# A change to a kernel

A Trainium2 kernel in Tile. Each change is traced through the code before it is run; then its result is given, and at the end why.

## The inputs

From the reference program:

~~~python
D_MODEL = 2048
BATCH = 1
SEQ = 256
DEPTH = 1
HEAD_DIM = 64
N_HEADS_SWA = 16
N_KV_SWA = 2
N_HEADS_FOX = 16
WINDOW = 128
BLOCK = 128
D_FF = 5632
CONV_WIDTH = 3
EPS = 1e-6
D_SWA = N_HEADS_SWA * HEAD_DIM
D_KV_SWA = N_KV_SWA * HEAD_DIM
D_FOX = N_HEADS_FOX * HEAD_DIM
D_MIX = D_SWA + D_FOX
D_IN = D_SWA + 2 * D_KV_SWA + 3 * D_FOX + N_HEADS_FOX
kernel_name = "hymba_swa_sink_fox_alibi_convffn"
_drawn_inputs = setup_inputs
def setup_inputs(seed: int = 0) -> dict:
    key = jax.random.key(seed)
    ks = jax.random.split(key, 17)
    f32 = jnp.float32
    nrm = lambda k, shape, s: jax.random.normal(k, shape, f32) * s
    gain = lambda k, n: 1.0 + 0.05 * jax.random.normal(k, (DEPTH, n), f32)
    return {
        "x": jax.random.normal(ks[0], (BATCH, SEQ, D_MODEL), f32),
        "pre_mix_g": gain(ks[1], D_MODEL),
        "w_in": nrm(ks[2], (DEPTH, D_MODEL, D_IN), D_MODEL ** -0.5),
        "b_forget": 2.0 + 0.5 * jax.random.normal(ks[3], (DEPTH, N_HEADS_FOX), f32),
        "sinks": nrm(ks[4], (DEPTH, N_HEADS_SWA), 1.0),
        "grp_swa_g": gain(ks[5], D_SWA),
        "grp_fox_g": gain(ks[6], D_FOX),
        "w_out": nrm(ks[7], (DEPTH, D_MIX, D_MODEL), D_MIX ** -0.5),
        "post_mix_g": gain(ks[8], D_MODEL),
        "pre_ffn_g": gain(ks[9], D_MODEL),
        "w_up": nrm(ks[10], (DEPTH, D_MODEL, 2 * D_FF), D_MODEL ** -0.5),
        "conv_w": nrm(ks[11], (DEPTH, CONV_WIDTH, 2 * D_FF), CONV_WIDTH ** -0.5),
        "conv_b": nrm(ks[12], (DEPTH, 2 * D_FF), 0.02),
        "w_down": nrm(ks[13], (DEPTH, D_FF, D_MODEL), D_FF ** -0.5),
        "post_ffn_g": gain(ks[14], D_MODEL),
    }
def setup_inputs(seed=0):
    import zlib
    import numpy as np
    out = dict(_drawn_inputs(seed))
    spreads = {}
    factors = {'conv_b': 3.541}
    for name, (base, spread) in spreads.items():
        noise = np.random.default_rng([zlib.crc32(name.encode()), seed]).standard_normal(out[name].shape)
        drawn = base * np.exp(spread * noise) if base else spread * noise
        out[name] = __import__('jax').numpy.asarray(drawn.astype(out[name].dtype))
    for name, factor in factors.items():
        out[name] = (out[name] * factor).astype(out[name].dtype)
    return out
~~~

## The kernel

This version passes the check below. Parts that the changes do not touch are left out, as marked.

~~~python
from contextlib import ExitStack
import concourse.bass as bass
import concourse.tile as tile
from concourse import mybir
from concourse._compat import with_exitstack
from concourse.masks import make_identity
F32 = mybir.dt.float32
F32R = mybir.dt.float32r
BF16 = mybir.dt.bfloat16
AF = mybir.ActivationFunctionType
ALU = mybir.AluOpType
AX = mybir.AxisListType
PSUM = bass.MemoryType.PSUM
DRAM = bass.MemoryType.DRAM
P = 128
S = 256
D = 2048
DFF = 5632
H = 16
KT = D // P
EPS = 1e-6
NEG = -1e30
FHALF = 22
HOLD = 3
FAST = (0, 2, 4, 6)
@with_exitstack
def hybrid_layer(ctx: ExitStack, tc: tile.TileContext, x, pre_mix_g, w_in, b_forget, sinks,
# ... lines 28 to 31 left out
    xf, of = x[0], out[0]
    w_in, w_out, w_up, w_down = w_in[0], w_out[0], w_up[0], w_down[0]
    conv_w = conv_w[0]
    const = ctx.enter_context(tc.tile_pool(name="const", bufs=1))
    main = ctx.enter_context(tc.tile_pool(name="main", bufs=1))
    wp = ctx.enter_context(tc.tile_pool(name="wp", bufs=4))
    small = ctx.enter_context(tc.tile_pool(name="small", bufs=4))
    ps = ctx.enter_context(tc.tile_pool(name="ps", bufs=1, space=PSUM))
    ctx.enter_context(tc.manual_schedule(engines={mybir.EngineType.PE}))
    def bank(tag="acc"):
        return ps.tile([P, 512], F32, tag=tag, bufs=4, name="bank_" + tag)
    now, todo = [0], {}
    def tick():
        now[0] += 1
        for f in todo.pop(now[0], []):
            f()
    def later(n, f):
        todo.setdefault(now[0] + n, []).append(f)
    UNIT = 1024
    WB = 5
    def w_load(src, a, c, pin=False):
        raw = wp.tile([P, UNIT], F32, tag="raw", bufs=5, name="raw")
        i = sp.dma_start(raw[:, :a * c].rearrange("p (a c) -> p a c", a=a), src)
        if pin:
            tc.keep_in_program_order(i)
        return raw, a, c
    LOW = 56
    def w_parts(n, keep=None, still=False):
        if keep and keep[0] is None:
            return keep[1]
        if keep:
            return [keep[0].tile([P, UNIT], F32R, tag="h" + x, bufs=keep[1], name="w" + x)[:, :n]
                    for x in ("hi", "lo")]
        hi = wp.tile([P, UNIT], F32R, tag="whi", bufs=WB, name="whi")
        lo = wp.tile([P, UNIT + 128], F32R, tag="wlo", bufs=WB, name="wlo")
        c = LOW if still else 0
        return [hi[:, :n], lo[:, c:c + n]]
    def w_high(unit, keep=None, still=False):
        raw, a, c = unit
        n = a * c
        hi, lo = w_parts(n, keep, still)
        act.copy(hi, raw[:, :n])
        def low():
            dve.tensor_tensor(lo, raw[:, :n], hi.bitcast(F32), op=ALU.subtract)
        return [x.rearrange("p (a c) -> p a c", a=a) for x in (hi, lo)], low
    def w_split(unit, pin=False, keep=None, begun=None, between=None, still=False):
        raw, a, c = unit
        n = a * c
# ... lines 80 to 92 left out
    def w_unit(src, a, c, keep=None):
        return w_split(w_load(src, a, c), keep=keep)
    def w_rows(w, k0, a, c0, c):
        return w[k0 * P:(k0 + a) * P, c0:c0 + c].rearrange("(a p) c -> p a c", p=P)
    ident = const.tile([P, P], F32, tag="ident", name="ident")
    make_identity(nc, ident)
    ones = const.tile([P, P], F32, tag="ones", name="ones")
    pool.memset(ones, 1.0)
    mhalf = const.tile([P, 1], F32, tag="mhalf", name="mhalf")
    pool.memset(mhalf, -0.5)
    const.tile([P, 120], F32, tag="room", name="room_c")
    small.tile([P, 112], F32, tag="room", bufs=1, name="room_s")
    gpre = const.tile([16, P], F32, tag="gpre", name="gpre")
    act.dma_start(gpre, pre_mix_g.rearrange("o (a p) -> (o a) p", p=P))
    x_in = main.tile([P, 2, D], F32, tag="x", name="x_in")
    xv = xf.rearrange("(t p) c -> p t c", p=P)
    first = [[], []]
    head = wp.tile([P, UNIT], F32, tag="raw", bufs=5, name="raw")
    for i in range(2):
        cs = slice(i * 256, (i + 1) * 256)
        tc.keep_in_program_order(sp.dma_start(x_in[:, :, cs], xv[:, :, cs]))
        tc.keep_in_program_order(
            sp.dma_start(head[:, i * 512:(i + 1) * 512].rearrange("p (a c) -> p a c", a=2),
                         w_rows(w_in, i * 2, 2, 1024, 256)))
    first[0].append((head, 4, 256))
    first[1].append(w_load(w_rows(w_in, 0, 4, 0, 256), 4, 256, True))
    def first_load(c):
        cs = slice(c * 512, (c + 1) * 512)
        tc.keep_in_program_order(sp.dma_start(x_in[:, :, cs], xv[:, :, cs]))
        for i, c0 in enumerate((1024, 0)):
            first[i].append(w_load(w_rows(w_in, c * 4, 4, c0, 256), 4, 256, True))
    first_load(1)
    junk = const.tile([P, 512], BF16, tag="junk", bufs=1, name="junk")
    dve.memset(junk, 0.0)
    warm = bank()
    def warm_up(n):
        for i in range(n):
            pe.matmul(warm, junk[:, 0:P], junk, start=True, stop=True)
    warm_up(6)
    gcol = const.tile([P, 48], F32, tag="gcol", name="gcol")
    gb = bank("att")
    pe.transpose(gb[:, :16], gpre, ident[:16, :16])
    act.copy(gcol[:, 0:16], gb[:, :16])
    def rstd_of(ssq, n, out_tag):
        v = small.tile([P, 1], F32, tag="rv", name="rv")
        dve.tensor_scalar(v, ssq, 1.0 / n, EPS, op0=ALU.mult, op1=ALU.add)
        r = small.tile([P, 1], F32, tag=out_tag, bufs=2, name=out_tag)
        pool.tensor_tensor(r, v, mhalf, op=ALU.pow)
        return r
    hT = main.tile([P, KT, 512], F32R, tag="hT", name="hT")
    def to_T(srcs, t0, n, g0, pin=False):
        for part in range(2):
            for kt, tb in srcs:
                hi = hT[:, kt, t0:t0 + n]
                gk = gcol[:, g0 + kt:g0 + kt + 1]
                if part == 0:
                    i = act.activation(hi, tb, AF.Copy, scale=gk)
                else:
                    i = dve.scalar_tensor_tensor(hT[:, kt, 256 + t0:256 + t0 + n], tb, gk,
                                                 hi.bitcast(F32), op0=ALU.mult, op1=ALU.subtract)
                if pin:
                    tc.keep_in_program_order(i)
    def diag_of(r):
        dg = small.tile([P, P], F32, tag="diag", bufs=2, name="diag")
        dve.tensor_scalar(dg, ident, r, None, op0=ALU.mult)
        return dg
    def row_of(dgs, bk):
        for t, dg in enumerate(dgs):
            pe.matmul(bk[:, t * P:(t + 1) * P], ones, dg, start=True, stop=True)
        return bk[:, 0:256]
    def unit_T(parts, u, banks, ticks=True, halves=False):
        hi, lo = parts
        def high(a):
            kt = u * 4 + a
            for m, b in enumerate(banks):
                pe.matmul(b, hi[:, a, m * P:(m + 1) * P], hT[:, kt, :], start=(kt == 0),
                          stop=(kt == KT - 1))
        def low(a):
            for m, b in enumerate(banks):
                pe.matmul(b[:, 256:512], lo[:, a, m * P:(m + 1) * P],
                          hT[:, u * 4 + a, 0:256], start=False, stop=False)
        high(0)
        high(1)
        if halves:
            low(0)
            low(1)
        high(2)
        if ticks:
            tick()
        for a in range(2 if halves else 0, 4):
            low(a)
        high(3)
        if ticks:
            tick()
    def proj_T(w, c0, banks):
        for v in (0, 2):
            parts = [w_split(w_load(w_rows(w, u * 4, 4, c0, 256), 4, 256), still=True)
                     for u in (v, v + 1)]
            steps = [(u, a) for u in range(2) for a in range(4)]
            def high(u, a):
                kt = (v + u) * 4 + a
                for m, b in enumerate(banks):
                    pe.matmul(b, parts[u][0][:, a, m * P:(m + 1) * P], hT[:, kt, :],
                              start=(kt == 0), stop=(kt == KT - 1))
            def low(u, a):
                for m, b in enumerate(banks):
                    pe.matmul(b[:, 256:512], parts[u][1][:, a, m * P:(m + 1) * P],
                              hT[:, (v + u) * 4 + a, 0:256], start=False, stop=False)
            for n, (u, a) in enumerate(steps[:-1]):
                high(u, a)
                if n in (2, 5):
                    tick()
            for n, (u, a) in enumerate(steps):
                low(u, a)
                if n == 4:
                    tick()
            high(*steps[-1])
            tick()
    def proj_T4(w, c0, banks):
        parts = {}
        def get(*us):
            for u in us:
                parts[u] = w_split(w_load(w_rows(w, u * 4, 4, c0, 256), 4, 256), still=True)
        def high(kt):
            u, a = divmod(kt, 4)
            for m, b in enumerate(banks):
                pe.matmul(b, parts[u][0][:, a, m * P:(m + 1) * P], hT[:, kt, :],
                          start=(kt == 0), stop=(kt == KT - 1))
        def low(kt):
            u, a = divmod(kt, 4)
            for m, b in enumerate(banks):
                pe.matmul(b[:, 256:512], parts[u][1][:, a, m * P:(m + 1) * P],
                          hT[:, kt, 0:256], start=False, stop=False)
        get(0, 1)
        for kt in range(8):
            high(kt)
        for kt in range(8):
            low(kt)
        tick()
        get(2, 3)
        for kt in range(8, 16):
            low(kt)
        for kt in range(8, 16):
            high(kt)
    def mm3(b, lhs, t, hi, lo, cols, first, last):
        h, l = lhs[:, t * P:(t + 1) * P], lhs[:, 256 + t * P:256 + (t + 1) * P]
        for i, (a, r) in enumerate(((h, hi), (h, lo), (l, hi))):
            pe.matmul(b, a, r[:, cols], start=(first and i == 0), stop=(last and i == 2))
    def split(hi, lo, src):
        act.copy(hi, src)
        dve.tensor_tensor(lo, src, hi.bitcast(F32), op=ALU.subtract)
    with tc.tile_pool(name="mixp", bufs=1) as mp:
        oT = [mp.tile([P, 512], F32R, tag="oT", bufs=16, name=f"oT{j}") for j in range(16)]
        sqs = mp.tile([P, 2, S], F32, tag="sqs", name="sqs")
        att = tc.tile_pool(name="att", bufs=1)
        ap = att.__enter__()
        rpre, dpre = [], []
        sqx = [small.tile([P, 4], F32, tag=f"sqx{t}", bufs=1, name=f"sqx{t}") for t in range(2)]
        def x_part(c, k2s, tag="att"):
            srcs = []
            for k2 in k2s:
                for j in range(2):
                    if tag == "acc" or j == 0:
                        tb = bank(tag)
                    kt = c * 4 + k2 * 2 + j
                    for t in range(2):
                        pe.transpose(tb[:, j * 256 + t * P:j * 256 + (t + 1) * P],
                                     x_in[:, t, kt * P:(kt + 1) * P], ident)
                    srcs.append((kt, tb[:, j * 256:(j + 1) * 256]))
            to_T(srcs, 0, 256, 0, True)
        squares = [(c, t) for c in range(4) for t in range(2)]
        def x_square(n):
            for _ in range(n):
                c, t = squares.pop(0)
                tc.keep_in_program_order(
                    act.activation(junk, x_in[:, t, c * 512:(c + 1) * 512], AF.Square,
                                   accum_out=sqx[t][:, c:c + 1]))
        scr = main.tile([P, 2 * D], F32, tag="y", name="scr")
        rowk, rowq, dist, u0, u1 = (scr[:, i * 256:(i + 1) * 256] for i in range(5))
        rot = [0]
        def scratch():
            rot[0] += 1
            i = 6 + rot[0] % 10
            return scr[:, i * 256:(i + 1) * 256]
        def rows_pre():
            rb = row_of(dpre, bank("att"))
            dve.tensor_copy(rowk, rb)
            act.activation(rowq, rb, AF.Copy, scale=0.125)
        begun = w_parts(UNIT, still=True)
        tc.keep_in_program_order(dve.tensor_copy(begun[0][:, 0:512], head[:, 0:512]))
        x_part(0, (0,), "acc")
        bkv = [bank("att"), bank("att")]
        bq0 = [bank(), bank()]
        for u in range(4):
            if u:
                parts = w_split(first[0][u], True, still=True)
            else:
                parts = w_split(first[0][u], True, begun=begun,
                                between=lambda: x_part(0, (1,), "acc"))
            if u < 2:
                first_load(u + 2)
            unit_T(parts, u, bkv, False, u == 0)
            if u:
                x_square((2, 3, 2)[u - 1])
            parts = w_split(first[1][u], True, still=True)
            if u == 0:
                x_square(1)
            if u < 3:
                x_part(u + 1, (0, 1))
            else:
                for t in range(2):
                    st = small.tile([P, 1], F32, tag="st", name="st")
                    dve.tensor_reduce(st, sqx[t], axis=AX.X, op=ALU.add)
                    rpre.append(rstd_of(st, D, f"rpre{t}"))
                    dpre.append(diag_of(rpre[t]))
                later(2, rows_pre)
            unit_T(parts, u, bq0)
        gst = const.tile([32, P], F32, tag="gst", name="gst")
        sp.dma_start(gst[0:16, :], pre_ffn_g.rearrange("o (a p) -> (o a) p", p=P))
        sp.dma_start(gst[16:24, :], grp_swa_g.rearrange("o (a p) -> (o a) p", p=P))
        sp.dma_start(gst[24:32, :], grp_fox_g.rearrange("o (a p) -> (o a) p", p=P))
        bfb = const.tile([P, H], F32, tag="bfb", name="bfb")
        sp.dma_start(bfb, b_forget[0].partition_broadcast(P))
        snk = const.tile([P, H], F32, tag="snk", name="snk")
        sp.dma_start(snk, sinks[0].partition_broadcast(P))
        nsnk = const.tile([P, H], F32, tag="nsnk", name="nsnk")
        pool.tensor_scalar(nsnk, snk, -1.0, None, op0=ALU.mult)
        def gains():
            gb2 = bank("att")
            pe.transpose(gb2[:, :32], gst, ident[:32, :32])
            dve.tensor_copy(gcol[:, 16:48], gb2[:, :32])
        later(5, gains)
        pool.iota(dist, pattern=[[-1, 256]], base=P, channel_multiplier=1,
                  allow_small_or_imprecise_dtypes=True)
        pool.affine_select(out=dist, in_=dist, compare_op=ALU.is_ge, fill=-NEG, base=P,
                           pattern=[[-1, 256]], channel_multiplier=1)
        pool.affine_select(out=dist, in_=dist, compare_op=ALU.is_ge, fill=-NEG, base=-1,
                           pattern=[[1, 256]], channel_multiplier=-1)
        for u, base in ((u0, 0), (u1, -P)):
            pool.memset(u, 1.0)
            pool.affine_select(out=u, in_=u, compare_op=ALU.is_ge, fill=0.0, base=base,
                               pattern=[[1, 256]], channel_multiplier=-1)
        vpa = ap.tile([P, 2, 2, P], F32R, tag="vpa", name="vpa")
        vpb = main.tile([P, 2, 2, 8, P], F32R, tag="x", name="vpb")
        NK = 3
        keys = ap.tile([P, 2 * NK, S], F32R, tag="keys", name="keys")
        khi, klo = ([keys[:, i + n, :] for i in range(NK)] for n in (0, NK))
        halves = slice(0, 64), slice(64, 128)
        c_dram = tc.dram_tile([H, S], F32, name="c_dram")
        def evac_sum(b, dst, row):
            c = scratch()
            act.copy(c, b[:, 256:512])
            dve.tensor_tensor(dst, b[:, 0:256], c, op=ALU.add)
            pool.tensor_tensor(dst, dst, row, op=ALU.mult)
        def q_pair(b):
            q = scratch()
            evac_sum(b, q, rowq)
            qh = ap.tile([P, 256], F32R, tag="qh", bufs=6, name="qh")
            ql = ap.tile([P, 256], F32R, tag="ql", bufs=6, name="ql")
            split(qh, ql, q)
            return qh, ql
        def k_pair(b, i):
            k = scratch()
            evac_sum(b, k, rowk)
            split(khi[i], klo[i], k)
        tiles = (1, slice(0, 256)), (0, slice(256, 384))
        def attend(j, q, ki, values, table, h0, sink, at, shared=False):
            qh, ql = q
            kh, kl = khi[ki], klo[ki]
            st = {}
            def scores():
                p = st["p"]
                sb = [bank("att") for _ in range(2)]
                passes = ((qh, kh), (ql, kh), (qh, kl))
                for cs, t, nk in ((slice(0, 256), 1, 256), (slice(256, 384), 0, P)):
                    for n, (a, b) in enumerate(passes):
                        for e, r in enumerate(halves):
                            pe.matmul(sb[e][:, cs], a[r, t * P:(t + 1) * P], b[r, 0:nk],
                                      start=(n == 0), stop=(n == 2))
                nm = small.tile([P, 2, 2], F32, tag="nm", name="nm")
                for t, cs in tiles:
                    for e in range(2):
                        dve.tensor_tensor_reduce(
                            p[:, e, cs], sb[e][:, cs], p[:, e, cs], -1.0,
                            nsnk[:, h0 + e:h0 + e + 1] if sink else -NEG,
                            ALU.add, ALU.min, nm[:, t, e:e + 1])
                rs = small.tile([P, 2, 2], F32, tag="rs", name="rs")
                if sink:
                    es = small.tile([P, 2, 2], F32, tag="es", name="es")
                    sk = snk[:, h0:h0 + 2].unsqueeze(1).to_broadcast([P, 2, 2])
                    dve.tensor_tensor(es, nm, sk, op=ALU.add)
                    act.activation(es, es, AF.Exp)
                for t, cs in tiles:
                    for e in range(2):
                        act.activation(p[:, e, cs], p[:, e, cs], AF.Exp, bias=nm[:, t, e:e + 1],
                                       scale=-1.0, accum_out=rs[:, t, e:e + 1])
                if sink:
                    dve.tensor_tensor(rs, rs, es, op=ALU.add)
                dve.reciprocal(rs, rs)
                for t, cs in tiles:
                    for e in range(2):
                        dve.tensor_scalar(p[:, e, cs], p[:, e, cs], rs[:, t, e:e + 1], None,
                                          op0=ALU.mult)
            def transposes():
                p = st["p"]
                st["h"] = ap.tile([P, 2, 384], F32R, tag="ph", name="ph")
                st["l"] = ap.tile([P, 2, 384], F32R, tag="pl", name="pl")
                for e in range(2):
                    pb = bank("att")
                    for i, c in enumerate((256, 0, P)):
                        pe.transpose(pb[:, i * P:(i + 1) * P], p[:, e, c:c + P], ident)
                    split(st["h"][:, e, :], st["l"][:, e, :], pb[:, :384])
            def weighted():
                ph, pl = st["h"], st["l"]
                o = bank("att")
                ov = o.rearrange("p (e q) -> p e q", e=2)
                first, second = slice(0, 256), slice(256, 384)
                if shared:
                    for n, p in enumerate((ph, pl)):
                        pe.matmul(ov, values(0), p[:, :, first], start=(n == 0), stop=False)
                    for n, p in enumerate((ph, pl)):
                        pe.matmul(ov[:, :, P:256], values(1), p[:, :, second], start=False,
                                  stop=(n == 1))
                    low = ap.tile([64, 2, 256], F32, tag="olow", name="olow")
                    act.copy(low, ov[64:128])
                    s = scratch()
                    for e, r in enumerate(halves):
                        dve.tensor_tensor(s[r, :], ov[0:64, e, :], low[:, e, :], op=ALU.add)
                    return [(slice(0, P), s)]
                passes = ((0, ph), (1, ph), (0, pl))
                for n, (hl, p) in enumerate(passes):
                    pe.matmul(ov, values(hl, 0), p[:, :, first], start=(n == 0), stop=False)
                for n, (hl, p) in enumerate(passes):
                    pe.matmul(ov[:, :, P:256], values(hl, 1), p[:, :, second], start=False,
                              stop=(n == 2))
                return [(r, ov[r, e, :]) for e, r in enumerate(halves)]
            def pv():
                sq = ap.tile([P, 256], F32, tag="sqo", bufs=1, name="sqo")
                for r, o in weighted():
                    g = gcol[r, 32 + j:33 + j]
                    hi, lo = oT[j][r, 0:256], oT[j][r, 256:512]
                    act.activation(hi, o, AF.Copy, scale=g)
                    act.activation(sq[r, :], o, AF.Square)
                    dve.scalar_tensor_tensor(lo, o, g, hi.bitcast(F32), op0=ALU.mult,
                                             op1=ALU.subtract)
                acc = sqs[:, j // 8, :]
                if j % 8 == 0:
                    pool.tensor_copy(acc, sq)
                else:
                    pool.tensor_tensor(acc, acc, sq, op=ALU.add)
            def tables():
                st["p"] = ap.tile([P, 2, 384], F32, tag="p", bufs=2, name="p")
                table(st["p"])
            for n, f in zip((max(at[0] - 3, 1),) + at, (tables, scores, transposes, pv)):
                later(n, f)
        def swa_pair(p, q, at):
            def table(t):
                for e in range(2):
                    slope = 2.0 ** (-8.0 * (2 * p + e + 1) / H)
                    pool.tensor_scalar(t[:, e, 0:256], dist, -slope, None, op0=ALU.mult)
                    pool.tensor_scalar(t[:, e, 256:384], dist[:, P:256], -slope, None,
                                       op0=ALU.mult)
            attend(p, q, p // 4, lambda t: vpa[:, t, p // 4, :], table, 2 * p, True, at,
                   True)
        cq = ap.tile([P, 2, H], F32, tag="cq", name="cq")
        def fox_pair(p, q, ki, at):
            def table(t):
                cb = ap.tile([P, 2, 256], F32, tag="cb", bufs=2, name="cb")
                sp.dma_start(cb.rearrange("p e k -> p (e k)"),
                             c_dram[2 * p:2 * p + 2, :].rearrange("e k -> (e k)")
                             .partition_broadcast(P))
                for e in range(2):
                    h = 2 * p + e
                    pool.tensor_scalar(t[:, e, 0:256], cb[:, e, :], -1.0, cq[:, 1, h:h + 1],
                                       op0=ALU.mult, op1=ALU.add)
                    pool.tensor_scalar(t[:, e, 256:384], cb[:, e, 0:P], -1.0, cq[:, 0, h:h + 1],
                                       op0=ALU.mult, op1=ALU.add)
                v = t[:, :, P:384]
                pool.affine_select(out=v, in_=v, compare_op=ALU.is_ge, fill=NEG, base=0,
                                   pattern=[[0, 4], [-1, P]], channel_multiplier=1)
            attend(8 + p, q, ki, lambda hl, t: vpb[:, hl, t, p, :], table, 2 * p, False, at)
        def stages(n, m):
            return n, n + 6 + 3 * m, n + 9 + 4 * m
        def kv_a():
            k32 = scratch()
            evac_sum(bkv[0], k32, rowk)
            ksw = scratch()
            sp.dma_start(ksw[64:128, :], k32[0:64, :])
            sp.dma_start(ksw[0:64, :], k32[64:128, :])
            for i, (e_src, o_src) in enumerate(((k32, ksw), (ksw, k32))):
                for r, src in zip(halves, (e_src, o_src)):
                    split(khi[i][r, :], klo[i][r, :], src[r, :])
            v32 = scratch()
            evac_sum(bkv[1], v32, rowk)
            def v_T():
                vb = bank("att")
                for t in range(2):
                    pe.transpose(vb[:, t * P:(t + 1) * P], v32[:, t * P:(t + 1) * P], ident)
                vv = vb[:, :256].rearrange("p (t k d) -> p t k d", t=2, k=2)
                split(vpa[:, :, :, 0:64], vpa[:, :, :, 64:128], vv)
            later(3, v_T)
        kv_a()
        for g in range(4):
            if g == 0:
                b2 = bq0
            else:
                b2 = [bank(), bank()]
                proj_T(w_in, g * 256, b2)
            for m in range(2):
                swa_pair(2 * g + m, q_pair(b2[m]), stages(7 + 8 * g, m))
        z = ap.tile([P, 2, H], F32, tag="z", name="z")
        for p0, npair, cols in ((0, 3, 384), (3, 3, 384), (6, 2, 272)):
            b2 = [bank(), bank()]
            c0 = 3328 + p0 * P
            per = 3 if cols == 272 else 2
            for k0 in range(0, KT, per):
                na = min(per, KT - k0)
                hi, lo = w_unit(w_rows(w_in, k0, na, c0, cols), na, cols)
                for a in range(na):
                    kt = k0 + a
                    for t, b in enumerate(b2):
                        mm3(b[:, :cols], hT[:, kt, :], t, hi[:, a, :], lo[:, a, :],
                            slice(0, cols), kt == 0, kt == KT - 1)
                    if kt % 4 != 0:
                        tick()
            for t, b in enumerate(b2):
                bv = b[:, :npair * P].rearrange("p (j c) -> p j c", c=P)
                vh, vl = vpb[:, 0, t, p0:p0 + npair, :], vpb[:, 1, t, p0:p0 + npair, :]
                act.activation(vh, bv, AF.Copy, scale=rpre[t])
                dve.scalar_tensor_tensor(vl, bv, rpre[t], vh.bitcast(F32), op0=ALU.mult,
                                         op1=ALU.subtract)
                if cols == 272:
                    dve.scalar_tensor_tensor(z[:, t, :], b[:, 256:272], rpre[t], bfb,
                                             op0=ALU.mult, op1=ALU.add)
        az = ap.tile([P, 2, H], F32, tag="az", name="az")
        act.activation(az, z, AF.Abs)
        act.activation(az, az, AF.Exp, scale=-1.0)
        act.activation(az, az, AF.Ln, bias=1.0)
        lf = ap.tile([P, 2, H], F32, tag="lf", name="lf")
        dve.scalar_tensor_tensor(lf, z, 0.0, az, op0=ALU.min, op1=ALU.subtract)
        def cumsum():
            cb0 = bank("att")
            pe.matmul(cb0[:H, 0:256], lf[:, 0, :], u0, start=True, stop=False)
            pe.matmul(cb0[:H, 0:256], lf[:, 1, :], u1, start=False, stop=True)
            cT = scr[0:H, 1280:1536]
            dve.tensor_copy(cT, cb0[:H, 0:256])
            sp.dma_start(c_dram, cT)
            cb1 = bank("att")
            pe.matmul(cb1[:, 0:H], u0[:, 0:P], lf[:, 0, :], start=True, stop=True)
            pe.matmul(cb1[:, H:2 * H], u0[:, P:256], lf[:, 0, :], start=True, stop=False)
            pe.matmul(cb1[:, H:2 * H], u1[:, P:256], lf[:, 1, :], start=False, stop=True)
            dve.tensor_copy(cq, cb1[:, 0:2 * H].rearrange("p (t h) -> p t h", t=2))
        later(7, cumsum)
        def group_rstd(i, into):
            gbk = bank("att")
            for t in range(2):
                pe.matmul(gbk[:, t:t + 1], sqs[:, i, t * P:(t + 1) * P], ones[:, 0:1],
                          start=True, stop=True)
            for t in range(2):
                into.append(rstd_of(gbk[:, t:t + 1], 1024, f"rg{i}{t}"))
        rstd_a, rstd_b = [], []
        later(30, lambda: group_rstd(0, rstd_a))
        for g in range(4):
            bq = [bank(), bank()]
            proj_T(w_in, 1280 + g * 256, bq)
            qs = [q_pair(b) for b in bq]
            bk = [bank(), bank()]
            proj_T(w_in, 2304 + g * 256, bk)
            for m in range(2):
                ki = (2 * g + m + 2) % NK
                k_pair(bk[m], ki)
                fox_pair(2 * g + m, qs[m], ki, stages(6, m))
        later(stages(6, 1)[2] + 4, lambda: group_rstd(1, rstd_b))
        mix_sb = main.tile([P, 2, D], F32, tag="y", name="mix_sb")
        mix = [[mix_sb[:, t, n * 512:(n + 1) * 512] for n in range(4)] for t in range(2)]
        def out_half(half, evac, chunks):
            for n in chunks:
                b2 = [bank(), bank()]
                for u in range(4):
                    hi, lo = w_unit(w_rows(w_out, half * 8 + u * 2, 2, n * 512, 512), 2, 512)
                    for a in range(2):
                        k = u * 2 + a
                        for t in range(2):
                            mm3(b2[t], oT[half * 8 + k], t, hi[:, a, :], lo[:, a, :],
                                slice(0, 512), k == 0, k == 7)
                        tick()
                for t, b in enumerate(b2):
                    evac(t, n, b)
        def evac_a(t, n, b):
            act.activation(mix[t][n], b, AF.Copy, scale=rstd_a[t])
        out_half(0, evac_a, range(4))
        att.__exit__(None, None, None)
        hold = tc.tile_pool(name="hold", bufs=1)
        hp = hold.__enter__()
        gbc = hp.tile([P, D], F32, tag="gbc", name="gbc_mix")
        sp.dma_start(gbc, post_mix_g[0].partition_broadcast(P))
        x_sb = main.tile([P, 2, D], F32, tag="x", name="x_sb")
        for t in range(2):
            sp.dma_start(x_sb[:, t, :], xf[t * P:(t + 1) * P, :])
        msq = [small.tile([P, 5], F32, tag=f"msq{t}", bufs=1, name=f"msq{t}") for t in range(2)]
        def evac_b(t, n, b, h=None):
            i, cs = (n, slice(0, 512)) if h is None else (4 if h else n,
                                                          slice(h * 256, h * 256 + 256))
            m = mix[t][n][:, cs]
            dve.scalar_tensor_tensor(m, b[:, cs], rstd_b[t], m, op0=ALU.mult, op1=ALU.add)
            act.activation(junk[:, cs], m, AF.Square, accum_out=msq[t][:, i:i + 1])
            pool.tensor_tensor(m, m, gbc[:, n * 512:(n + 1) * 512][:, cs], op=ALU.mult)
        out_half(1, evac_b, range(2))
        hT2 = main.tile([P, KT, 512], F32R, tag="hT", name="hT2")
# ... lines 602 to 604 left out
        sq2 = [small.tile([P, 4], F32, tag=f"sqm{t}", bufs=1, name=f"sqm{t}") for t in range(2)]
        def mix_rstd(t):
            st = small.tile([P, 1], F32, tag="st", name="st_m")
            dve.tensor_reduce(st, msq[t][:, 0:4 + t], axis=AX.X, op=ALU.add)
            rmix.append(rstd_of(st, D, f"rmix{t}"))
        def residual(t, n):
            xs = x_sb[:, t, n * 512:(n + 1) * 512]
            dve.scalar_tensor_tensor(xs, mix[t][n], rmix[t], xs, op0=ALU.mult, op1=ALU.add)
        def turn(t, n):
            tb = bank("att")
            for j in range(4):
                c = n * 512 + j * P
                pe.transpose(tb[:, j * P:(j + 1) * P], x_sb[:, t, c:c + P], ident)
            kts = [(n * 4 + j, tb[:, j * P:(j + 1) * P]) for j in range(4)]
            def high():
                for kt, b in kts:
                    act.activation(hT[:, kt, t * P:(t + 1) * P], b, AF.Copy,
                                   scale=gcol[:, 16 + kt:17 + kt])
            def low():
                for kt, b in kts:
                    dve.scalar_tensor_tensor(hT[:, kt, 256 + t * P:256 + (t + 1) * P], b,
                                             gcol[:, 16 + kt:17 + kt],
                                             hT[:, kt, t * P:(t + 1) * P].bitcast(F32),
                                             op0=ALU.mult, op1=ALU.subtract)
            return high, low
        def x_squares(t):
            for n in range(4):
                act.activation(junk, x_sb[:, t, n * 512:(n + 1) * 512], AF.Square,
                               accum_out=sq2[t][:, n:n + 1])
        def out_cols(n, t, cs):
            b = bank()
            for k, hi, lo in kept[n]:
                mm3(b[:, cs], oT[8 + k], t, hi, lo, cs, k == 0, k == 7)
            return b
        order = tc.manual_schedule(engines={mybir.EngineType.Activation, mybir.EngineType.DVE,
                                            mybir.EngineType.Pool})
        order.__enter__()
        whole = slice(0, 512)
        kept = {2: [], 3: []}
        pieces = []
        for n in (2, 3):
            for u in range(4):
                raw = w_load(w_rows(w_out, 8 + u * 2, 2, n * 512, 512), 2, 512)
                (hi, lo), low = w_high(raw, (hp, 4) if n == 2 else None)
                low()
                kept[n] += [(u * 2 + a, hi[:, a, :], lo[:, a, :]) for a in range(2)]
                if n == 3 and u == 3:
# ... lines 652 to 655 left out
        def gate_unit(u):
            (hi, lo), low = w_high(w_load(w_rows(w_up, u * 4, 4, 0, 256), 4, 256),
                                       still=True)
            gate.extend((hi[:, i, :], lo[:, i, :]) for i in range(4))
            return low
        gate_unit(0)()
        evac_b(0, 3, out_cols(3, 0, whole))
# ... lines 663 to 671 left out
        lows[0]()
        for _, low in turns:
            low()
        evac_b(1, 2, out_cols(2, 1, slice(0, 256)), 0)
        lows[1]()
        turns = [turn(0, 2), turn(0, 3)]
        for high, _ in turns:
            high()
        turns[0][1]()
        evac_b(1, 2, out_cols(2, 1, slice(256, 512)), 1)
        turns[1][1]()
        mix_rstd(1)
# ... lines 684 to 686 left out
    with tc.tile_pool(name="ffn", bufs=1) as fp:
        cst = fp.tile([88, 4, P], F32, tag="cst", name="cst")
# ... lines 689 to 691 left out
        cw = fp.tile([P, 4, 88], F32, tag="cw", name="cw")
        rowf = fp.tile([P, 256], F32, tag="rowf", name="rowf")
        def ffn_tables():
            for t in range(2):
                st2 = small.tile([P, 1], F32, tag="st", name="st_x")
                dve.tensor_reduce(st2, sq2[t], axis=AX.X, op=ALU.add)
                dffn.append(diag_of(rstd_of(st2, D, f"rffn{t}")))
            def rows():
                cbk = bank("att")
                for k in range(4):
                    pe.transpose(cbk[:, k * 88:(k + 1) * 88], cst[:, k, :], ident[:88, :88])
                dve.tensor_copy(cw.rearrange("p k c -> p (k c)"), cbk[:, :352])
                dve.tensor_copy(rowf, row_of(dffn, bank("att")))
            return rows
        NU = 4
        ubuf, rings, cnt = [], {}, [0]
        ROOM = 4128
        def conv_room():
            room = fp.tile([P, ROOM], F32, tag="room", name="room")
            ubuf[:] = [room[:, i * 258:(i + 1) * 258] for i in range(NU)]
            for u in ubuf:
                pool.memset(u[:, 0:2], 0.0)
            at = NU * 258
            for tag, n in (("cs", 3), ("yg", 4), ("yv", 4)):
                rings[tag] = [room[:, at + i * 256:at + (i + 1) * 256] for i in range(n)]
                at += n * 256
        def from_ring(tag):
            r = rings[tag]
            r.append(r.pop(0))
            return r[-1]
        conv_room()
        y_sb = main.tile([P, 2, D], F32, tag="y", name="y_sb")
        def conv(b, ch, dst_tag):
            u = ubuf[cnt[0] % NU]
            cnt[0] += 1
            c = from_ring("cs")
            act.copy(c, b[:, 256:512])
            dve.tensor_tensor(u[:, 2:258], b[:, 0:256], c, op=ALU.add)
            pool.tensor_tensor(u[:, 2:258], u[:, 2:258], rowf, op=ALU.mult)
# ... lines 731 to 738 left out
        def first_gate():
            banks = [bank(), bank()]
            def one(t, u):
                ts = slice(t * P, t * P + P)
                both = u >= 2
                ls = slice(0, 256) if both else ts
                def v(x):
                    return x.rearrange("p (h t c) -> p h t c", h=2, t=2)[:, :, t, :]
                for low in (False, True)[:1 if both and t == 0 else 2]:
                    for kt in range(u * 4, u * 4 + 4):
                        hi, lo = gate[kt]
                        for m, b in enumerate(banks):
                            ms = slice(m * P, (m + 1) * P)
                            if low:
# ... lines 753 to 775 left out
        def token_sums(into, y0, y1):
            s = fp.tile([P, 4, P], F32, tag="cst", name="s")
            a11, a21 = y0[:, 0:P], y0[:, P:256]
            a12, a22 = y1[:, 0:P], y1[:, P:256]
            dve.tensor_tensor(s[:, 0, :], a21, a22, op=ALU.add)
            dve.tensor_tensor(s[:, 2, :], a11, a21, op=ALU.subtract)
            dve.tensor_tensor(s[:, 1, :], s[:, 0, :], a11, op=ALU.subtract)
            dve.tensor_tensor(s[:, 3, :], a12, s[:, 1, :], op=ALU.subtract)
            split(into[:, 0:512], into[:, 512:UNIT], s.rearrange("p k c -> p (k c)"))
        def product(b, lh, ll, rhs, cols, first, last, to=None):
            hi, lo = rhs
            for i, (a, r) in enumerate(((lh, hi), (lh, lo), (ll, hi))):
                pe.matmul(b[:, to] if to else b, a, r[:, cols], start=(first and i == 0),
                          stop=(last and i == 2))
        def fast_pass(G, sums, order, k00, c0, load, tb, early, late, add_early, hold=1,
# ... lines 791 to 793 left out
            def of(k, t):
                return G[k][:, t * P:(t + 1) * P], G[k][:, 256 + t * P:256 + (t + 1) * P]
            def parts(src, n, into=None):
                hi, lo = into or w_parts(n)
                split(hi, lo, src)
                return hi, lo
# ... lines 800 to 802 left out
            started, held = set(), []
            def first(bk):
                new = id(bk) not in started
                started.add(id(bk))
                return new
# ... lines 808 to 813 left out
                    def s_of(j):
                        return (sums[:, i, j * P:(j + 1) * P],
                                sums[:, i, 512 + j * P:512 + (j + 1) * P])
# ... lines 817 to 849 left out
            def block(i, bk=None, cols=None):
                b, t, c = blocks[i]
                for n, (k, w) in enumerate(held):
                    product(bk or b, *of(k, t), w, cols or c, bk is not None and n == 0,
                            n == len(held) - 1, cols and slice(cols.start - 512, cols.stop - 512))
            return block
        ysq = [small.tile([P, 5], F32, tag=f"ysq{t}", bufs=1, name=f"ysq{t}") for t in range(2)]
        for half in range(2):
            G = [fp.tile([P, 512], F32R, tag="G", bufs=FHALF, name=f"G{j}") for j in range(FHALF)]
# ... lines 859 to 861 left out
            for g in range(FHALF // 2):
# ... lines 863 to 886 left out
                if g in FAST:
                    if sums is None:
                        sums = main.tile([P, len(FAST), UNIT], F32R, tag="x", name="sums")
                    token_sums(sums[:, FAST.index(g), :], *ys)
            def down(t, n, b, h=None):
                i, cs = (n, slice(0, 512)) if h is None else (n + h, slice(h * 256, h * 256 + 256))
                ys = y_sb[:, t, n * 512:(n + 1) * 512][:, cs]
                dve.tensor_tensor(ys, b[:, cs], ys, op=ALU.add)
                act.activation(junk[:, cs], ys, AF.Square, accum_out=ysq[t][:, i:i + 1])
            extra = fp.tile([P, 2, UNIT], F32, tag="gbc", name="extra")
            tb = fp.tile([P, 3, UNIT], F32, tag="room", name="tb")
            spare = [extra[:, 0, :], extra[:, 1, :], tb[:, 2, :]]
            loads = [0]
            def load(src):
                i = loads[0] % 8
                loads[0] += 1
                if i < 5:
                    return w_load(src, 1, UNIT)[0]
                sp.dma_start(spare[i - 5].rearrange("p (a c) -> p a c", a=1), src)
                return spare[i - 5]
            for n in (0, 2):
# ... lines 908 to 911 left out
                def y_of(t, c):
                    return y_sb[:, t, (n + c) * 512:(n + c + 1) * 512]
                def add_early():
# ... lines 915 to 922 left out
                    s = fp.tile([P, 512], F32, tag="cst", name="s")
# ... lines 924 to 934 left out
                if final:
                    rest = main.tile([P, 2, 2, UNIT], F32R, tag="hT", name="rest")
# ... lines 937 to 950 left out
        def gain(t, n, h=None, into=None):
            cs = slice(0, 512) if h is None else slice(h * 256, h * 256 + 256)
            ys = y_sb[:, t, n * 512:(n + 1) * 512][:, cs]
            pool.tensor_tensor(ys if into is None else into, ys,
                               gbf[:, n * 512:(n + 1) * 512][:, cs], op=ALU.mult)
        def before_last(t, n):
            st = small.tile([P, 1], F32, tag="st", name="st_y")
            dve.tensor_reduce(st, ysq[t][:, 0:n], axis=AX.X, op=ALU.add)
            v = small.tile([P, 1], F32, tag="rv", name="rv")
            dve.tensor_scalar(v, st, 1.0 / D, EPS, op0=ALU.mult, op1=ALU.add)
            return v
        def rstd_y(t, n, v):
            v2 = small.tile([P, 1], F32, tag="rv", name="rv")
            dve.scalar_tensor_tensor(v2, ysq[t][:, n:n + 1], 1.0 / D, v, op0=ALU.mult, op1=ALU.add)
            r = small.tile([P, 1], F32, tag="ry", bufs=2, name="ry")
            pool.tensor_tensor(r, v2, mhalf, op=ALU.pow)
            return r
        def finish(t, cs, r, q, y=None):
            dve.scalar_tensor_tensor(y_sb[:, t, cs], y_sb[:, t, cs] if y is None else y, r,
                                     x_back[:, t, cs], op0=ALU.mult, op1=ALU.add)
            q.dma_start(of[t * P:(t + 1) * P, cs], y_sb[:, t, cs])
# ... lines 972 to 974 left out
        x_back = main.tile([P, 2, D], F32, tag="x", name="x_back")
        for t in range(2):
            sp.dma_start(x_back[:, t, :], x_dram[t * P:(t + 1) * P, :])
        gbf = fp.tile([P, D], F32, tag="gbc", name="gbc_ffn")
# ... lines 979 to 998 left out
        last = fp.tile([P, 256], F32, tag="last", name="last")
# ... lines 1000 to 1012 left out
_INS = ['x', 'pre_mix_g', 'w_in', 'b_forget', 'sinks', 'grp_swa_g', 'grp_fox_g', 'w_out',
        'post_mix_g', 'pre_ffn_g', 'w_up', 'conv_w', 'conv_b', 'w_down', 'post_ffn_g']
_OUTS = [((1, 256, 2048), 'float32')]
def kernel(**inputs):
# ... lines 1017 to 1023 left out
    for name in _INS:
        a = _np.ascontiguousarray(inputs[name])
        arrays[f"in_{name}_dram"] = a
        args.append(nc.dram_tensor(f"in_{name}_dram", a.shape, _mybir.dt.from_np(a.dtype), kind="ExternalInput").ap())
    for i, (shape, dtype) in enumerate(_OUTS):
        dt = _mybir.dt.from_np(_np.dtype(dtype))
        args.append(nc.dram_tensor(f"out_{i}_dram", shape, dt, kind="ExternalOutput").ap())
# ... lines 1031 to 1036 left out
~~~

## The check

Each version is built for the chip and then run in the instruction-level simulator with its race detector on. The run must end, and the outputs must be finite and agree with the reference within bounds. A version can fail by a data race, a semaphore race, a deadlock, NaN or inf, wrong values, a read of memory that it has not written, or a refusal by the build. The simulator fills memory that was never written with NaN and refuses most reads of bytes that still belong to an earlier tile. Tile gives a tile its slot at its first write; tiles of one tag take their slots in the order in which the code first writes them, while other ready work may be reordered; a deadlock over slots is found when the kernel is built. The race detector takes semaphore waits and drains, with what follows from them, as order. Queue order serves between TensorE's matmuls and transposes, except in the row-tile case below; on another engine it does not order a compute instruction's write after an earlier compute instruction's read, whatever the distance. It also counts as data races, when nothing orders them, two engines on one PSUM bank and 32-partition quadrant, reads included; two matmuls from different row tiles of one tiling mode into one bank and quadrant; and two Pool instructions in which different Q7 cores both read or both write the same 16 partitions, the cores being counted from each operand's start partition. A wait on an engine's compute instruction covers its earlier compute instructions. Most reads of SBUF or PSUM bytes last written under another tensor's name are refused, padding included.

## Change 1, to the kernel above

~~~diff
--- before.py
+++ after.py
@@ -333,7 +333,7 @@
             pool.affine_select(out=u, in_=u, compare_op=ALU.is_ge, fill=0.0, base=base,
                                pattern=[[1, 256]], channel_multiplier=-1)
         vpa = ap.tile([P, 2, 2, P], F32R, tag="vpa", name="vpa")
-        vpb = main.tile([P, 2, 2, 8, P], F32R, tag="x", name="vpb")
+        vpb = main.tile([P, 2, 8, 2, 2, 64], F32R, tag="x", name="vpb")
         NK = 3
         keys = ap.tile([P, 2 * NK, S], F32R, tag="keys", name="keys")
         khi, klo = ([keys[:, i + n, :] for i in range(NK)] for n in (0, NK))
@@ -395,8 +395,9 @@
                                           op0=ALU.mult)
             def transposes():
                 p = st["p"]
-                st["h"] = ap.tile([P, 2, 384], F32R, tag="ph", name="ph")
-                st["l"] = ap.tile([P, 2, 384], F32R, tag="pl", name="pl")
+                both = ap.tile([P, 2, 2, 384], F32R, tag="phl", name="phl")
+                st["h"], st["l"] = both[:, :, 0, :], both[:, :, 1, :]
+                st["both"] = both
                 for e in range(2):
                     pb = bank("att")
                     for i, c in enumerate((256, 0, P)):
@@ -419,13 +420,20 @@
                     for e, r in enumerate(halves):
                         dve.tensor_tensor(s[r, :], ov[0:64, e, :], low[:, e, :], op=ALU.add)
                     return [(slice(0, P), s)]
-                passes = ((0, ph), (1, ph), (0, pl))
-                for n, (hl, p) in enumerate(passes):
-                    pe.matmul(ov, values(hl, 0), p[:, :, first], start=(n == 0), stop=False)
-                for n, (hl, p) in enumerate(passes):
-                    pe.matmul(ov[:, :, P:256], values(hl, 1), p[:, :, second], start=False,
-                              stop=(n == 2))
-                return [(r, ov[r, e, :]) for e, r in enumerate(halves)]
+                s = scratch()
+                low = ap.tile([64, 2, 256], F32, tag="olow", name="olow")
+                for e, r in enumerate(halves):
+                    if e:
+                        o = bank("att")
+                        ov = o.rearrange("p (e q) -> p e q", e=2)
+                    p = st["both"][:, e]
+                    pe.matmul(ov, values(e, 0), p[:, :, first], start=True, stop=False)
+                    pe.matmul(ov[:, :, P:256], values(e, 1), p[:, :, second], start=False,
+                              stop=True)
+                    act.copy(low[:, e, :], ov[64:128, 0, :])
+                    dve.tensor_tensor(low[:, e, :], ov[0:64, 0, :], low[:, e, :], op=ALU.add)
+                    dve.tensor_tensor(s[r, :], ov[0:64, 1, :], low[:, e, :], op=ALU.add)
+                return [(slice(0, P), s)]
             def pv():
                 sq = ap.tile([P, 256], F32, tag="sqo", bufs=1, name="sqo")
                 for r, o in weighted():
@@ -470,7 +478,7 @@
                 v = t[:, :, P:384]
                 pool.affine_select(out=v, in_=v, compare_op=ALU.is_ge, fill=NEG, base=0,
                                    pattern=[[0, 4], [-1, P]], channel_multiplier=1)
-            attend(8 + p, q, ki, lambda hl, t: vpb[:, hl, t, p, :], table, 2 * p, False, at)
+            attend(8 + p, q, ki, lambda e, t: vpb[:, t, p, e], table, 2 * p, False, at)
         def stages(n, m):
             return n, n + 6 + 3 * m, n + 9 + 4 * m
         def kv_a():
@@ -516,8 +524,9 @@
                     if kt % 4 != 0:
                         tick()
             for t, b in enumerate(b2):
-                bv = b[:, :npair * P].rearrange("p (j c) -> p j c", c=P)
-                vh, vl = vpb[:, 0, t, p0:p0 + npair, :], vpb[:, 1, t, p0:p0 + npair, :]
+                bv = b[:, :npair * P].rearrange("p (j e c) -> p (j e) c", e=2, c=64)
+                vh, vl = (vpb[:, t, p0:p0 + npair, :, i, :].rearrange("p j e c -> p (j e) c")
+                          for i in range(2))
                 act.activation(vh, bv, AF.Copy, scale=rpre[t])
                 dve.scalar_tensor_tensor(vl, bv, rpre[t], vh.bitcast(F32), op0=ALU.mult,
                                          op1=ALU.subtract)
~~~

### Trace

1. The diff, hunk by hunk.
 - `vpb`: shape `[P,2,2,8,P]` becomes `[P,2,8,2,2,64]`, in `main`, tag "x".
 - `transposes`: tags "ph" and "pl" become one tile `both` `[P,2,2,384]`, tag "phl"; `st["h"]` and `st["l"]` are views of it.
 - `weighted`, fox branch: takes a `scratch()` slice of `scr`, a tile "olow", two "att" banks in place of one, 4 matmuls in place of 6, then one ACT copy and two DVE adds per head.
 - `fox_pair`: the `values` lambda becomes `vpb[:, t, p, e]`.
 - V evacuation: `bv`, `vh` and `vl` become `[P, 2*npair, 64]` views.

2. `vpb` bytes. Old: 2·2·8·128 = 4096 elements. New: 2·8·2·2·64 = 4096 elements. Both are 16 KiB, the same as `x_in` `[P,2,D]`. The tag does not grow.

3. V writes. `vpb[:, t, p0:p0+npair, :, i, :]` has j step 256, e step 128 and c step 1. Merging (j e) gives step 128 with count 2·npair, which is regular because 2·128 = 256. `bv` has (j e) step 64. For `npair` = 3 both are `[P,6,64]`, for `npair` = 2 `[P,4,64]`. The three trips cover pairs 0-2, 3-5 and 6-7, for t = 0 and 1 and i = 0 and 1, so every element is written before fox work reads it.

4. Stationary operand. `vpb[:, t, p, e]` is `[P,2,64]`, 128 contiguous columns: hi in 0-63, lo in 64-127. It has two free dims where a flat one stood, but the data is dense and 128 wide, within the 128×128 stationary operand. `values(e, 0)` in the fox branch matches the lambda's (e, t), while the shared branch keeps its one-argument lambda.

5. Arithmetic. `p = st["both"][:, e]` is `[P,2,384]`, where index 0 is ph and 1 is pl. Then ov[0:64,0] = Vhi·ph, ov[64:128,0] = Vlo·ph and ov[0:64,1] = Vhi·pl. The code sums exactly these three, the same three products as the old `passes`. ov[64:128,1] is Vlo·pl and is dropped. Values agree.

6. Accumulate bits. For each e the first matmul has `start=True` and covers 2·256 = 512 columns, a whole bank. The second, on `ov[:, :, P:256]`, has `start=False` and adds where the bits are set. The e = 1 bank is a new tile with its own start. No partial sum is lost.

7. Evacuation operands. `act.copy(low[:, e, :], ov[64:128, 0, :])` reads PSUM and writes SBUF partitions 0-63. Each DVE add has one PSUM input and one SBUF input, within the one-PSUM-input rule. The first add depends on the ACT copy through `low[:, e, :]`; the ACT read uses quadrants 2-3 and the DVE reads quadrants 0-1. The in-place add covers identical bytes. `s[r, :]` is filled for both halves before `pv` reads `slice(0, P)`. No data fault here.

8. Space. "ph" + "pl" was 2·768·4 = 6144 bytes, and "phl" is 1536·4 = 6144 bytes. "olow" already existed at the same shape for the shared branch. Growth is zero.

9. Does `scratch()` in the fox branch overwrite something live? It rotates over slices 6-15 of `scr`. The q, k and c users consume their slices within the same traced call. `v32` waits only for `later(3, v_T)`, well before any fox `pv`. `cT` is slice 5, outside the ring. Rotation itself is harmless.

10. How long does `scr` live now? `scr = main.tile([P, 2 * D], ..., tag="y")`, and `main` has `bufs=1`. Later comes `mix_sb = main.tile([P, 2, D], F32, tag="y")`, so it needs the very slot of `scr`. Before the change the last accesses of `scr` in the fox section were `q_pair` and `k_pair` for g = 3, traced before `mix_sb`. Now each fox `pv` also writes and reads `scr`, at its delayed tick.

11. Tick count for g = 3, counted from its last `tick()` at T. `stages(6,0)` = (6, 12, 15) and `stages(6,1)` = (6, 15, 19). So `pv` for pair 6 runs at T+15 and for pair 7 at T+19. Between g = 3 and `out_half(0, ...)` no `tick()` stands. In `out_half` each chunk gives 4·2 = 8 ticks: n = 0 is T+1..T+8, n = 1 is T+9..T+16, n = 2 is T+17..T+24. Pair 6 falls in chunk 1 and pair 7 in the third tick of chunk 2, both after `evac_a` of chunk 0 is traced.

12. What does chunk 0's `evac_a` need? `act.activation(mix[t][n], b, ...)` is the first write of `mix_sb`, so it needs slot "y". That slot is released only when all accessors of `scr` are done, including the `s` writes of pair 7 at T+19.

13. What does pair 7 need? Its DVE writes to `s` follow its `weighted` matmuls. PE is under `manual_schedule`, so these matmuls come after the code-order matmuls of chunk 2 from its start to T+19. Chunk 2 calls `bank()` twice on tag "acc", `bufs=4`. Chunk 0 holds two and chunk 1 holds two, so chunk 2's first matmul needs a bank of chunk 0, which frees only after chunk 0's `evac_a` reads it.

14. Could chunk 0's banks free some other way? Only `evac_a(t, n, b)` reads them, and both calls write `mix_sb`. Could ACT be reordered around it? ACT is not manually ordered here, but the missing item is a slot, and no reorder frees it. The cycle is: `evac_a` chunk 0 → slot "y" → pair 7's `s` → pair 7's PE matmuls → PE order behind chunk 2's first matmul → "acc" bank → `evac_a` chunk 0.

15. Does pair 6 alone close a cycle? Its `pv` at T+15 is in chunk 1, whose two "acc" banks come from g = 3's `bk`, freed by `k_pair`. It would only delay. Pair 7 is what closes the ring.

16. "att" banks: one extra per fox `pv`. Each is read only by its own ACT and DVE work, which needs no later PE work before g = 3's tail. No earlier block appears.

17. `w_split` and part of `kernel` are left out; neither changes which tile `evac_a` writes nor the lifetime of `scr`.

18. Weighing: layout, products, bits and operand rules hold. The slot cycle in steps 12-14 follows from code order and counts on every schedule, and would be met while slots are assigned at build time. The forecast is a deadlock over slot "y" and the "acc" banks.

Verdict before the run: it deadlocks (chance of passing: 4 in 100).

### Result

The version deadlocked.

~~~text
DeadlockException: Deadlock detected!
Tile x_sb_3481 (needed by I-3482, InstDMACopy from kernel.py::600) is waiting for a slot of tag 'x' of pool 'main' (bufs=1); all of that tag's slots are held by vpb_439.
Tile mix_sb_3001 (needed by I-3172, InstActivation from kernel.py::591) is waiting for a slot of tag 'y' of pool 'main' (bufs=1); all of that tag's slots are held by scr_137.
Tile bank_acc_3294 (needed by I-3302, InstMatmult from kernel.py::240) is waiting for a slot of tag 'acc' of pool 'ps' (bufs=4); all of that tag's slots are held by bank_acc_3002, bank_acc_3003, bank_acc_3174, bank_acc_3175.
Tile whi_3421 (needed by I-3423, InstTensorCopy from kernel.py::86) is waiting for a slot of tag 'whi' (without tag= or offset=, a tile's tag is its name) of pool 'wp' (bufs=5); all of that tag's slots are held by whi_3298, whi_3316, whi_3352, whi_3370, whi_3403.
Tile raw_3524 (needed by I-3525, InstDMACopy from kernel.py::54) is waiting for a slot of tag 'raw' (without tag= or offset=, a tile's tag is its name) of pool 'wp' (bufs=5); all of that tag's slots are held by raw_3419, raw_3437, raw_3455, raw_3488, raw_3506.
If the tiles on a line above must be live at the same time, raise bufs= for their tag or give some of them another tag.
  line 1040, in kernel: with _tile.TileContext(nc) as tc:
~~~

## Trying a fix

Steps 10-14 found this ring: `mix_sb_3001` waits for slot "y" under `scr_137`, and `bank_acc_3294` for banks 3002, 3003, 3174 and 3175. This repair keeps delayed fox sums out of `scr`; "olow" already reserves 128 partitions, so with its unused upper half it can hold them without growth.

~~~diff
--- before.py
+++ after.py
@@ -421,6 +421,6 @@
                         dve.tensor_tensor(s[r, :], ov[0:64, e, :], low[:, e, :], op=ALU.add)
                     return [(slice(0, P), s)]
-                s = scratch()
-                low = ap.tile([64, 2, 256], F32, tag="olow", name="olow")
+                low = ap.tile([P, 2, 256], F32, tag="olow", name="olow")
+                s = low[:, 0, :]
                 for e, r in enumerate(halves):
                     if e:
@@ -431,7 +431,8 @@
                     pe.matmul(ov[:, :, P:256], values(e, 1), p[:, :, second], start=False,
                               stop=True)
-                    act.copy(low[:, e, :], ov[64:128, 0, :])
-                    dve.tensor_tensor(low[:, e, :], ov[0:64, 0, :], low[:, e, :], op=ALU.add)
-                    dve.tensor_tensor(s[r, :], ov[0:64, 1, :], low[:, e, :], op=ALU.add)
+                    part = low[0:64, e, :]
+                    act.copy(part, ov[64:128, 0, :])
+                    dve.tensor_tensor(part, ov[0:64, 0, :], part, op=ALU.add)
+                    dve.tensor_tensor(s[r, :], ov[0:64, 1, :], part, op=ALU.add)
                 return [(slice(0, P), s)]
             def pv():
~~~

`scr` again ends with the traced q and k work, so `evac_a` can open slot "y". Head 0's sum overwrites its own finished partial; head 1's goes to partitions 64-127 of column block 0, while its partial stays in block 1. The tile remains 2048 bytes per partition. It now lives until `pv` has read it, but those readers need no later PE work. The two-dimensional stationary view remains the main unproved part, a modest risk. Chance of passing: 88 in 100.

The patched version passed the check.

The run confirms that the ring is gone and the outputs agree with the reference; the patched version was not run on a chip. The patch cures the fault and keeps the change's four matmuls and layout. It gives up overlap: "olow" has one slot, so the next pair's copy into it waits until `pv` has read the sum. A separate tile in `ap` for the sum would also do if its space fits.

## Why change 1 failed

The rule is that a single-slot tag passes to the next tile only after the last access of the tile that holds it. It comes from the stated Tile behaviour and the message. Before the change, the fox branch returned PSUM views to `pv`, so the deferred work of a fox pair never touched `scr`. Its last accesses were traced before `out_half`, and none stood behind a matmul that needed a bank of chunk 0.

On a chip. The build stops while the instructions are being ordered, so no program exists and nothing reaches a chip.

The trace in hindsight. The forecast was right. Steps 10 to 14 decided it, and the recount holds: `stages(6, 1)` gives 6, 15, 19, and 8 ticks per chunk put T+17 to T+24 in chunk 2. Step 15, that pair 6 closes no ring, agrees with chunk 1's banks being among those held. The deadlock left the layout, arithmetic and operand claims of steps 3 to 7 untested in the simulator. The patched version keeps the layout and the four matmuls and passes, while its adds write the sum to another place. The ring did not rest on left-out lines.

To carry over. When a change adds a use of a shared scratch tile inside deferred work, find the tick at which its last use lands, and check whether a later tile of the same single-slot tag must be written before the in-order PE queue can reach it.
